# A change to a kernel

A Trainium2 kernel in raw Bass. Each change is traced through the code before it is run; then its result is given, and at the end why.

## The inputs

From the reference program:

~~~python
D_MODEL = 1024
BATCH = 1
SEQ = 256
DEPTH = 2
N_MIXERS = 2
N_POOL_LAYERS = (DEPTH + 1) // 2
N_ATTN_LAYERS = DEPTH // 2
POOL_WINDOWS = (2, 4, 8, 16)
N_POOL_GROUPS = len(POOL_WINDOWS)
POOL_GROUP_DIM = D_MODEL // N_POOL_GROUPS
HEAD_DIM = 64
N_Q_HEADS = D_MODEL // HEAD_DIM
N_KV_HEADS = 4
GQA_GROUP = N_Q_HEADS // N_KV_HEADS
WINDOW = 128
BLOCK = 128
ROPE_THETA = 500000.0
ROT_DIM = HEAD_DIM // 4
D_FF = 2816
LN_EPS = 1e-5
DEEPNORM_ALPHA = (2 * DEPTH) ** 0.25
DEEPNORM_BETA = (8 * DEPTH) ** -0.25
NEG_INF = -1e30
kernel_name = "hybrid_pool_swa_sink_macaron_deepnorm"
_drawn_inputs = setup_inputs
def setup_inputs(seed: int = 0) -> dict:
    key = jax.random.key(seed)
    ks = jax.random.split(key, 16)
    f32 = jnp.float32
    D, F = D_MODEL, D_FF
    QKV = (N_Q_HEADS + 2 * N_KV_HEADS) * HEAD_DIM
    x = jax.random.normal(ks[0], (BATCH, SEQ, D), f32)
    offs = jax.random.randint(ks[1], (BATCH, 1), 0, 1024, dtype=jnp.int32)
    positions = jnp.arange(SEQ, dtype=jnp.int32)[None, :] + offs
    ln_g = 1.0 + 0.02 * jax.random.normal(ks[2], (DEPTH, 3, D), f32)
    ln_b = 0.02 * jax.random.normal(ks[3], (DEPTH, 3, D), f32)
    ffn_w_gate = jax.random.normal(ks[4], (DEPTH, 2, D, F), f32) * D ** -0.5
    ffn_w_up = jax.random.normal(ks[5], (DEPTH, 2, D, F), f32) * D ** -0.5
    ffn_w_down = jax.random.normal(ks[6], (DEPTH, 2, F, D), f32) * (F ** -0.5 * DEEPNORM_BETA)
    pool_w = jax.random.normal(ks[7], (N_POOL_LAYERS, N_POOL_GROUPS, POOL_GROUP_DIM, POOL_GROUP_DIM), f32) * (POOL_GROUP_DIM ** -0.5 * DEEPNORM_BETA)
    pool_b = 0.01 * jax.random.normal(ks[8], (N_POOL_LAYERS, D), f32)
    pool_scale = 1.0 + 0.1 * jax.random.normal(ks[9], (N_POOL_LAYERS, D), f32)
    attn_w_qkv = jax.random.normal(ks[10], (N_ATTN_LAYERS, D, QKV), f32) * D ** -0.5
    attn_b_qkv = 0.01 * jax.random.normal(ks[11], (N_ATTN_LAYERS, QKV), f32)
    attn_sinks = 0.5 * jax.random.normal(ks[12], (N_ATTN_LAYERS, N_Q_HEADS), f32)
    attn_w_o = jax.random.normal(ks[13], (N_ATTN_LAYERS, N_Q_HEADS * HEAD_DIM, D), f32) * ((N_Q_HEADS * HEAD_DIM) ** -0.5 * DEEPNORM_BETA)
    attn_b_o = 0.01 * jax.random.normal(ks[14], (N_ATTN_LAYERS, D), f32)
    return {"x": x, "positions": positions, "ln_g": ln_g, "ln_b": ln_b,
            "ffn_w_gate": ffn_w_gate, "ffn_w_up": ffn_w_up, "ffn_w_down": ffn_w_down,
            "pool_w": pool_w, "pool_b": pool_b, "pool_scale": pool_scale,
            "attn_w_qkv": attn_w_qkv, "attn_b_qkv": attn_b_qkv, "attn_sinks": attn_sinks,
            "attn_w_o": attn_w_o, "attn_b_o": attn_b_o}
def setup_inputs(seed=0):
    import zlib
    import numpy as np
    out = dict(_drawn_inputs(seed))
    spreads = {}
    factors = {'pool_b': 8.0, 'attn_b_qkv': 8.0, 'attn_sinks': 8.0, 'attn_b_o': 8.0}
    for name, (base, spread) in spreads.items():
        noise = np.random.default_rng([zlib.crc32(name.encode()), seed]).standard_normal(out[name].shape)
        drawn = base * np.exp(spread * noise) if base else spread * noise
        out[name] = __import__('jax').numpy.asarray(drawn.astype(out[name].dtype))
    for name, factor in factors.items():
        out[name] = (out[name] * factor).astype(out[name].dtype)
    return out
~~~

## The kernel

This version passes the check below. Parts that the changes do not touch are left out, as marked.

~~~python
import math
from contextlib import ExitStack
import numpy as np
import concourse.bass as bass
from concourse import mybir
P = 128
D = 1024
S = 256
F = 2816
KT = D // P
TT = S // P
UNITS = F // P
# ... lines 13 to 20 left out
GC = D // len(WINDOWS)
ALPHA = 4.0 ** 0.25
EPS = 1e-5
# ... lines 24 to 27 left out
POOL_UNITS = 2
WO_UNITS = 8
RAW_UNITS = 2
# ... lines 31 to 33 left out
D_POOL = UNITS
D_WO = 3 * UNITS + POOL_UNITS
X0 = [-2, UNITS - 4, 2 * UNITS - 6, 3 * UNITS - 8 + QKV_UNITS]
X_QKV = 3 * (UNITS - RAW_UNITS)
G_SLOTS = 2
D_SLOTS = 4
T_EVENT = {1: 1, 2: 2, 3: 3, 4: 4}
FFN_NORM = [0, 2, 3, 5]
FFN_EVENT = [0, 1, 2, 4]
QKV_EVENT = 3
def trunk_kernel(nc, x, positions, ln_g, ln_b, w_gate, w_up, w_down, pool_w, pool_b, pool_scale,
# ... lines 45 to 51 left out
    with ExitStack() as ctx:
        def sb(name, shape, dt=f32):
            return ctx.enter_context(nc.sbuf_tensor(name, shape, dt))
        def sem(name):
            return ctx.enter_context(nc.semaphore(name))
        raw_g = sb("raw_g", [P, 2, 2, 2048])
        raw_d = sb("raw_d", [P, 2, 2, 1024])
        g_hi = sb("g_hi", [P, G_SLOTS, 2048], f32r)
        g_lo = sb("g_lo", [P, G_SLOTS, 2048], f32r)
# ... lines 61 to 64 left out
        hT_hi = sb("hT_hi", [P, D_SLOTS, S], f32r)
        hT_lo = sb("hT_lo", [P, D_SLOTS, S], f32r)
        xn = sb("xn", [P, TT, D])
        ax = sb("ax", [P, TT, D])
# ... lines 69 to 71 left out
        gb = sb("gb", [P, 2, D])
# ... lines 73 to 76 left out
        stats = sb("stats", [P, 2, 6])
        mv = sb("mv", [P, 2, 2])
        rstd = sb("rstd", [P, 2, 2])
# ... lines 80 to 93 left out
        pT = [gb[:, i, :].rearrange("p (b h q) -> p b h q", b=2, h=4) for i in range(2)]
        ps = ctx.enter_context(nc.psum_tensor("ps", [P, 8, 512], f32))
        ACC = [[ps[:, 2 * t + h, :] for h in range(2)] for t in range(TT)]
        WORK = 4
# ... lines 98 to 100 left out
        g_hi_done = sem("g_hi_done")
        g_lo_done = sem("g_lo_done")
# ... lines 103 to 105 left out
        g_used = sem("g_used")
        d_used = sem("d_used")
        silu_done = sem("silu_done")
        hf_done = sem("hf_done")
        h_hi_done = sem("h_hi_done")
# ... lines 111 to 117 stand in the diff
        xf_lo_done = sem("xf_lo_done")
        xf_up_done = sem("xf_up_done")
        x_hi_done = sem("x_hi_done")
        x_lo_done = sem("x_lo_done")
        ax_done = sem("ax_done")
# ... lines 123 to 125 left out
        res_step = sem("res_step")
# ... lines 127 to 140 left out
        order = sem("dve_order")
        qkv_done = sem("qkv_done")
# ... lines 143 to 160 left out
        TASKS = [(g, n) for g in range(NKV) for n in range(TT)]
# ... lines 162 to 164 left out
        def raw_unit(G, half):
            c = raw_g[:, (G // 2) % 2, half, :].rearrange("p (k f) -> p k f", k=KT)
            return c[:, :, (G % 2) * P:(G % 2 + 1) * P]
        def raw_qkv(G, half):
            return raw_g[:, (G // 2) % 2, G % 2, half * 1024:(half + 1) * 1024].rearrange("p (k f) -> p k f", k=KT)
        def g_half(buf, X, half):
            return buf[:, X % G_SLOTS, half * 1024:(half + 1) * 1024].rearrange("p (k f) -> p k f", k=KT)
        def split_unit(f, u):
            return (X_QKV + u, G_QKV + u, raw_qkv) if f is None else (X0[f] + u, G0[f] + u, raw_unit)
# ... lines 174 to 179 stand in the diff
            gate_v = w_gate.rearrange("l i (k p) f -> (l i) p k f", p=P)
            up_v = w_up.rearrange("l i (k p) f -> (l i) p k f", p=P)
            down_v = w_down.rearrange("l i (u p) d -> (l i) p u d", p=P)
            qkv_v = w_qkv[0].rearrange("(k p) c -> p k c", p=P)
            wo_v = w_o[0].rearrange("(u p) d -> p u d", p=P)
            pool_v = pool_w[0].rearrange("g (k p) d -> p k g d", p=P)
            def load_gate_up(f, c, it=0):
                C = G0[f] // 2 + c
                if c == 2:
                    sp.wait_ge(g_used, G0[f] + RAW_UNITS)
                elif c > 2:
                    sp.wait_ge(g_lo_done, 2 * (X0[f] + 2 * c - 2) + 8 * it)
                elif f > 0:
                    sp.wait_ge(g_lo_done, 2 * (X0[f] + 2 * c))
# ... lines 194 to 196 left out
            def load_down(f, c, it=0):
                E = D0[f] // 2 + c
                after(sp, d_lo_done, 2 * (E - 1) + 4 * it)
                for m in range(2):
                    sp.dma_start(raw_d[:, E % 2, m, :], down_v[f, :, bass.ds(2 * c + m + 4 * it, 1), :].rearrange("p a d -> p (a d)")).then_inc(d_in[E % 2], 16)
            def load_d(E, srcs):
                after(sp, d_lo_done, 2 * (E - 1))
                for m, src in enumerate(srcs):
                    dst = raw_d[:, E % 2, m, :]
                    sp.dma_start(dst.rearrange("p (g d) -> p g d", g=4) if len(src.shape) == 3 else dst, src).then_inc(d_in[E % 2], 16)
            first = raw_g[:, 0, :, :].rearrange("p m (k f) -> p m k f", k=KT)
            for t in range(TT):
                sp.dma_start(xn[:, t, :], x[0, t * P:(t + 1) * P, :]).then_inc(x_in[t], 16)
                for m, w in enumerate((gate_v, up_v)):
                    sp.dma_start(first[:, m, :, t * P:(t + 1) * P], w[0, :, :, t * P:(t + 1) * P]).then_inc(unit0_in[m] if t == 0 else g_in[0], 16)
# ... lines 212 to 243 left out
        def _(gp):
            for j in range(HALF):
                gp.memset(invf[:, j:j + 1], float(np.float32(THETA) ** np.float32(-2.0 * j / ROT)))
            gp.memset(mhalf[:, :], -0.5).then_inc(consts, 1)
            gp.memset(kT[:, :, :, :], 0.0).then_inc(kz_done, 1)
            gp.wait_ge(g_used, 4)
            gp.dma_start(band[:, :, :], bands.rearrange("g p c -> p g c")).then_inc(band_in, 16)
            gp.dma_start(aux[:, 0:D], pool_scale[0:1, :].to_broadcast([P, D])).then_inc(aux_in, 16)
            gp.dma_start(aux[:, D:2 * D], pool_b[0:1, :].to_broadcast([P, D])).then_inc(aux_in, 16)
            gp.wait_ge(aux_in, 32)
            gp.tensor_tensor(aux[:, D:2 * D], aux[:, D:2 * D], aux[:, 0:D], ALU.mult).then_inc(bs_done, 1)
            def residual_mult(n, t):
                gp.wait_ge(xn_done, 4 * n + 2 * t + 2)
                gp.tensor_tensor(ax[:, t, :], xn[:, t, :], gb[:, 0, :], ALU.mult).then_inc(res_step, 1)
            def residual_add(step, t):
                gp.wait_ge(res_step, step + 3 + t)
                gp.tensor_tensor(ax[:, t, :], ax[:, t, :], gb[:, 1, :], ALU.add).then_inc(ax_done, 1)
            for n in range(6):
                if n > 0:
                    gp.wait_ge(ax_done, 2 * n + 2)
                if n == 4:
                    gp.wait_ge(oT_ps, len(TASKS))
                gp.dma_start(gb[:, 0, :], ln_g[n // 3, n % 3:n % 3 + 1, :].to_broadcast([P, D])).then_inc(gb_in, 16)
                gp.dma_start(gb[:, 1, :], ln_b[n // 3, n % 3:n % 3 + 1, :].to_broadcast([P, D])).then_inc(gb_in, 16)
                if n == 0:
                    for k in range(POOL_UNITS):
                        raw = raw_d[:, (D_POOL // 2) % 2, k, :]
                        if k == 0:
                            gp.wait_ge(d_in[(D_POOL // 2) % 2], 32 * (D_POOL // 4 + 1))
                        gp.tensor_tensor(raw, raw, aux[:, 0:D], ALU.mult).then_inc(d_scaled, 1)
                    gp.wait_ge(bs_done, 1)
                step = {0: 0, 3: 4}.get(n)
                if step is not None:
                    gp.wait_ge(gb_in, 32 * (n + 1))
                    gp.tensor_scalar(gb[:, :, :], gb[:, :, :], ALPHA, None, ALU.mult).then_inc(res_step, 1)
                    gp.wait_ge(res_step, step + 1)
                    if n == 3:
# ... lines 281 to 299 stand in the diff
                if n == 1:
                    gp.dma_start(aux[:, 0:1536], b_qkv[0:1, :].to_broadcast([P, 1536])).then_inc(aux_in, 16)
                    gp.dma_start(aux[:, 1536:2560], b_o[0:1, :].to_broadcast([P, D])).then_inc(aux_in, 16)
        def attention_act(act, g_split, d_split):
            def wo_split(k):
                d_split(D_WO + k)
# ... lines 306 to 331 left out
            def pT_copy(i):
                if TASKS[i][1] == 0:
                    act.wait_ge(pT_ps, i + 1)
                    if i == 0:
                        act.wait_ge(ax_done, 10)
# ... lines 337 to 371 left out
        def _(act):
            def g_split(f, u, it=0):
                X, G, src = split_unit(f, u)
                act.wait_ge(g_in[(G // 2) % 2], 32 * (G // 4 + 1) + 32 * it)
                after(act, g_used, (G0[f] + u - 3 if f is not None and u < 4 else G - 1) + 4 * it)
                for half in range(2):
                    act.activation(g_half(g_hi, X, half), src(G, half), ACT.Copy).then_inc(g_hi_done, 1)
            def d_split(E, it=0):
                if E == 0:
                    act.wait_ge(unit0_in[2], 16)
                else:
                    act.wait_ge(d_in[(E // 2) % 2], 32 * (E // 4 + 1) + 32 * it)
                after(act, d_used, E - D_SLOTS + 1 + 4 * it)
                act.activation(d_hi[:, E % D_SLOTS, :], raw_d[:, (E // 2) % 2, E % 2, :], ACT.Copy).then_inc(d_hi_done, 1)
            def silu_of(f, u, it=0):
                act.wait_ge(g_used, G0[f] + u + 1 + 4 * it)
                act.activation(silu[:, u % 2, :], ps[:, WORK + u % 2, 0:S], ACT.Silu).then_inc(silu_done, 1)
            def h_hi_of(f, u, it=0):
# ... lines 390 to 400 stand in the diff
                if u + 1 < UNITS:
                    d_split(D0[f] + u + 1, it)
            def channel_major(e):
                for t in range(TT):
                    act.wait_ge(tr_done, 4 * e + 2 * t + 2)
                    bank = ps[:, WORK + 3, :].rearrange("p (k s) -> p k s", k=4)
                    if e == 0:
                        act.activation(xf[:, t, 4:8, :], bank, ACT.Copy).then_inc(xf_up_done, 4)
                    else:
# ... lines 410 to 418 stand in the diff
                for q, ready in enumerate((xf_lo_done, xf_up_done)):
                    act.wait_ge(ready, 8 * e + 4 * t + 4)
                    act.activation(xT_hi[:, 4 * q:4 * q + 4, t * P:(t + 1) * P], xf[:, t, 4 * q:4 * q + 4, :], ACT.Copy).then_inc(x_hi_done, 1)
            act.dma_start(cst[:, 0, :], masks[0]).then_inc(ident_in, 16)
            act.dma_start(lnrow[:, 0, :], ln_g.rearrange("l n (k p) -> (l n k) p", p=P)).then_inc(small_in, 16)
# ... lines 424 to 429 left out
            channel_major(0)
            for f in range(FFNS):
                d_split(D0[f])
# ... lines 433 to 438 left out
                with act.Fori(0, (UNITS - 6) // 4) as it:
                    for u in range(4, 8):
                        unit(f, u, it)
                for u in range(UNITS - 2, UNITS):
                    unit(f, u)
                if f == 0:
                    for k in range(POOL_UNITS):
                        act.wait_ge(d_scaled, k + 1)
                        d_split(D_POOL + k)
                    for c in range(KT // 2):
                        act.wait_ge(u_done, c + 1)
# ... lines 450 to 459 stand in the diff
                    channel_major(QKV_EVENT)
                    attention_act(act, g_split, d_split)
                    g_split(3, RAW_UNITS)
                    channel_major(4)
        def rotary_tables(dve, link):
# ... lines 465 to 467 left out
            for i in range(4):
                grid = 2.0 ** (9 + 11 * i)
                part = math.floor(turn * grid) / grid if i < 3 else float(np.float32(turn))
                parts.append(part)
                turn -= part
            A = [ang[:, i] for i in range(8)]
            magic = 1.5 * 2.0 ** 23
            link(dve.tensor_copy(ang[:, 7, :, 0], pos_i[:, :]))
            link(dve.tensor_tensor(A[0], ang[:, 7, :, 0:1].to_broadcast([P, TT, HALF]),
                                   invf[:, :].rearrange("p (a j) -> p a j", a=1).to_broadcast([P, TT, HALF]), ALU.mult))
# ... lines 478 to 491 left out
        def attention_dve(dve, link, note, g_split, d_split):
# ... lines 493 to 500 left out
            def chunk(c, t):
                dve.wait_ge(qkv_done, 2 * c + t + 1)
                src = ps[:, (2 * c + t) % 4, :]
# ... lines 504 to 518 left out
            def scores(i):
                g, n = TASKS[i]
                s = sc[i % 2]
                if n == 0:
                    dve.wait_ge(s_done, i + 1)
                    after(dve, pT_ps, i - 1)
                    ins = dve.tensor_tensor(s[:, :, :], ps[:, WORK, :].rearrange("p (h j) -> p h j", h=4),
# ... lines 526 to 536 left out
                dve.tensor_scalar(st[:, 1, :], st[:, 5, :], -1.0, None, ALU.mult).then_inc(m_done, 1)
            def probabilities(i):
# ... lines 539 to 542 left out
                dve.tensor_tensor(sc[i % 2][:, :, :], sc[i % 2][:, :, :], st[:, 0, :].rearrange("p (h a) -> p h a", a=1).to_broadcast([P, 4, P]), ALU.mult).then_inc(p_done, 1)
            def pT_masked(i):
                if TASKS[i][1] == 1:
                    dve.wait_ge(pT_ps, i + 1)
                    src = ps[:, WORK + 2, :].rearrange("p (h q) -> p h q", h=4)
                    dve.tensor_tensor(pT[i % 2][:, 1], src, cst[:, 3:4, :].to_broadcast([P, 4, P]), ALU.mult)
                    dve.tensor_tensor(pT[i % 2][:, 0], src, prevT[:, :, :].to_broadcast([P, 4, P]), ALU.mult).then_inc(pT_v, 1)
            def o_lo(i):
# ... lines 551 to 553 left out
                for e, rows in enumerate((slice(0, HD), slice(HD, P))):
                    last = dve.tensor_tensor(xT_lo[rows, 2 * g:2 * g + 2, n * P:(n + 1) * P], bank[rows, :, e, :],
                                             xT_hi[rows, 2 * g:2 * g + 2, n * P:(n + 1) * P].bitcast(f32), ALU.subtract)
                last.then_inc(oT_lo_done, 1)
            dve.wait_ge(sin_done, 1)
            link(dve.tensor_scalar(rot[:, :, 2, :], rot[:, :, 1, :], -1.0, None, ALU.mult))
            dve.wait_ge(aux_in, 64)
            dve.wait_ge(cst_in, 16)
            dve.wait_ge(x_lo_done, 4 * QKV_EVENT + 4)
            link(dve.tensor_scalar(prevT[:, 0, :], cst[:, 3, :], -1.0, 1.0, ALU.mult, ALU.add))
            chunk(0, 0)
            g_split(None, 2)
            chunk(0, 1)
            g_split(None, 3)
# ... lines 568 to 573 stand in the diff
            scores(0)
            for i in range(len(TASKS)):
                probabilities(i)
                if i >= 1:
                    o_lo(i - 1)
# ... lines 579 to 584 left out
                if i >= 2:
                    d_split(D_WO + i)
            o_lo(len(TASKS) - 1)
        @block.vector
        def _(dve):
            count = [0]
            def note(ins):
                count[0] += 1
                ins.then_inc(order, 1)
                return count[0]
            def link(ins):
                dve.wait_ge(order, note(ins))
            def g_split(f, u, it=0, halves=(0, 1)):
# ... lines 598 to 605 stand in the diff
                dve.tensor_tensor(d_lo[:, E % D_SLOTS, :], raw_d[:, (E // 2) % 2, E % 2, :], d_hi[:, E % D_SLOTS, :].bitcast(f32), ALU.subtract).then_inc(d_lo_done, 1)
            def h_of(f, u, it=0):
                dve.wait_ge(silu_done, UNITS * f + u + 1 + 4 * it)
                dve.tensor_tensor(hf[:, u % 2, :], silu[:, u % 2, :], ps[:, WORK + u % 2, S:2 * S], ALU.mult).then_inc(hf_done, 1)
            def h_lo_of(f, u, it=0):
                dve.wait_ge(h_hi_done, UNITS * f + u + 1 + 4 * it)
# ... lines 612 to 622 stand in the diff
                if u + 1 < UNITS:
                    d_split(D0[f] + u + 1, it)
                if f == 0 and u in (2, 3):
                    dve.tensor_scalar(ax[:, u - 2, :], xn[:, u - 2, :], ALPHA, None, ALU.mult).then_inc(ax_done, 1)
# ... lines 627 to 653 stand in the diff
                for h in range(2):
                    dve.scalar_tensor_tensor(xn[:, t, HALVES[h]], xn[:, t, HALVES[h]], mv[:, t, 0:1], gb[:, 0, HALVES[h]],
                                             ALU.subtract, ALU.mult).then_inc(xn_done, 1)
                dve.wait_ge(rstd_done, 2 * n + t + 1)
                for h in range(2):
                    dve.wait_ge(xn_done, 4 * n + 2 * t + h + 1)
                    dve.scalar_tensor_tensor(xn[:, t, HALVES[h]], xn[:, t, HALVES[h]], rstd[:, t, 1:2], gb[:, 1, HALVES[h]],
                                             ALU.mult, ALU.add).then_inc(y_done, 1)
            def channel_major(e, t):
                dve.wait_ge(tr_done, 4 * e + 2 * t + 1)
                bank = ps[:, WORK + 2, :].rearrange("p (k s) -> p k s", k=4)
                if e == 0:
                    dve.tensor_copy(xf[:, t, 0:4, :], bank).then_inc(xf_lo_done, 4)
                else:
                    for k in range(4):
                        dve.tensor_scalar(xf[:, t, k, :], bank[:, k, :], lnT[:, 0, e, k:k + 1], lnT[:, 1, e, k:k + 1], ALU.mult, ALU.add).then_inc(xf_lo_done, 1)
            def x_lo(e, t):
                for q in range(2):
                    dve.wait_ge(x_hi_done, 4 * e + 2 * t + q + 1)
                    at = slice(4 * q, 4 * q + 4), slice(t * P, (t + 1) * P)
                    dve.tensor_tensor(xT_lo[:, at[0], at[1]], xf[:, t, at[0], :], xT_hi[:, at[0], at[1]].bitcast(f32),
                                      ALU.subtract).then_inc(x_lo_done, 1)
            def residual(n, t):
                if t == 0:
                    dve.wait_ge(gb_in, 32 * (n + 1))
                dve.wait_ge(xn_done, 4 * n + 2 * t + 2)
                link(dve.scalar_tensor_tensor(ax[:, t, :], xn[:, t, :], ALPHA, gb[:, 0, :], ALU.mult, ALU.mult))
                dve.scalar_tensor_tensor(ax[:, t, :], gb[:, 1, :], ALPHA, ax[:, t, :], ALU.mult, ALU.add).then_inc(ax_done, 1)
            for t in range(TT):
                channel_major(0, t)
            for t in range(TT):
                x_lo(0, t)
            for f in range(FFNS):
                d_split(D0[f])
                for u in range(4):
# ... lines 689 to 692 left out
                    if f == 0 and u == 2:
                        rotary_tables(dve, link)
                with dve.Fori(0, (UNITS - 6) // 4) as it:
                    for u in range(4, 8):
                        unit(f, u, it)
# ... lines 698 to 736 stand in the diff
        def pool_pe(pe, three):
            pe.wait_ge(band_in, 16)
            pe.wait_ge(hf_done, UNITS)
            for t in range(TT):
                for c in range(KT // 2):
                    for k in (2 * c, 2 * c + 1):
                        b = band[:, k // 2, :]
                        o = ps[:, WORK + c, (k % 2) * S:(k % 2 + 1) * S]
                        if k % 4 == 0:
                            pe.wait_ge(xn_done, 2 * t + k // 4 + 1)
                        if t == 0:
                            last = pe.matmul(o, xn[:, 0, k * P:(k + 1) * P], b[:, 0:S], start=k % 2 == 0, stop=False)
                            if k == 0:
                                last.then_inc(d_used, 1)
                        else:
                            last = pe.matmul(o[:, P:S], xn[:, 1, k * P:(k + 1) * P], b[:, S:S + P], start=False, stop=k % 2 == 1)
                    if t == 1:
                        last.then_inc(u_done, 1)
            for t in range(TT):
                for g in range(len(WINDOWS)):
                    for j in range(2):
                        k, E = 2 * g + j, D_POOL + j
                        if t == 0:
                            pe.wait_ge(u_lo_done, g + 1)
                            if g == 0:
                                pe.wait_ge(d_lo_done, E + 1)
                        tok = slice(t * P, (t + 1) * P)
                        w_hi, w_lo = (b[:, E % D_SLOTS, g * GC:(g + 1) * GC] for b in (d_hi, d_lo))
                        last = three(ACC[t][g // 2][:, (g % 2) * GC:(g % 2 + 1) * GC], xT_hi[:, k, tok], xT_lo[:, k, tok],
# ... lines 766 to 772 stand in the diff
                X = X_QKV + 2 * c + half
                bank = ps[:, (2 * c + t) % 4, :]
                tok = slice(t * P, (t + 1) * P)
                if part != 1:
                    if c == 0:
                        pe.wait_ge(x_hi_done, 4 * e + 2 * t + half + 1)
                    if c == 2 and half == 0:
                        pe.wait_ge(qkv_sb, t + 1)
                    for j in range(4):
                        if t == 0 and j % 2 == 0:
                            pe.wait_ge(g_lo_done, 2 * X + j // 2 + 1)
                        w_hi, w_lo = (b[:, X % G_SLOTS, 512 * j:512 * (j + 1)] for b in (g_hi, g_lo))
                        k = 4 * half + j
                        ins = pe.matmul(bank, xT_hi[:, k, tok], w_hi, start=k == 0, stop=False)
                        if j == 0 and (used or d_counted):
                            ins.then_inc(d_used if d_counted else g_used, 1)
                        pe.matmul(bank, xT_hi[:, k, tok], w_lo, start=False, stop=False)
                if part != 0:
                    if c == 0:
                        pe.wait_ge(x_lo_done, 4 * e + 2 * t + half + 1)
                    for j in range(4):
                        k = 4 * half + j
                        last = pe.matmul(bank, xT_lo[:, k, tok], g_hi[:, X % G_SLOTS, 512 * j:512 * (j + 1)], start=False, stop=k == KT - 1)
                    return last
            def to_channels(c, t, used=False):
# ... lines 798 to 804 left out
                for j in range(4):
                    src = kd[:, t, j, :, :].rearrange("p e d -> p (e d)") if c == 0 else xn[:, t, 512 * (c - 1) + P * j:512 * (c - 1) + P * (j + 1)]
                    last = pe.transpose(ps[:, (2 if c == 2 else WORK + 2) + t, P * j:P * (j + 1)], src, ident)
                    if j == 0 and used:
                        last.then_inc(g_used, 1)
                last.then_inc(qkT_ps, 1)
            def scores(i):
# ... lines 812 to 817 left out
                for h in range(4):
# ... lines 819 to 821 left out
                    last = pe.matmul(o, qT[:, head // 2, n * P:(n + 1) * P], kT[:, g, head % 2, keys], start=True, stop=True)
                last.then_inc(s_done, 1)
            def probs_T(i):
# ... lines 825 to 827 left out
                for h in range(4):
                    last = pe.transpose(ps[:, WORK + 2, P * h:P * (h + 1)], sc[i % 2][:, h, :], ident)
                last.then_inc(pT_ps, 1)
            def values(i):
# ... lines 832 to 837 left out
                v = [vd[:, t, g, :, :].rearrange("p e d -> p (e d)") for t in range(TT)]
                if i == 0:
                    pe.wait_ge(qkT_done, 4)
                if n == 1:
                    ins = pe.matmul(o, v[0], prev, start=True, stop=False)
                    if i == 1:
                        ins.then_inc(g_used, 1)
                pe.matmul(o, v[n], own, start=n == 0, stop=True).then_inc(oT_ps, 1)
            def wo(k, ts=(0, 1)):
                if ts[0] == 0:
                    pe.wait_ge(oT_lo_done, 2 * (k // 2) + (2 if ts[-1] == 1 else 1))
                    if k == 0:
                        pe.wait_ge(qkT_done, 6)
                else:
# ... lines 852 to 864 stand in the diff
            to_channels(0, 0)
            qkv(1, 1, 1).then_inc(qkv_done, 1)
            to_channels(0, 1, used=True)
            to_channels(1, 0)
            qkv(2, 0, 0)
            scores(0)
            to_channels(1, 1)
            qkv(2, 0, 1).then_inc(g_used, 1)
            for i in range(len(TASKS)):
# ... lines 874 to 881 left out
                if i < 2:
                    qkv(2, 1, i).then_inc(qkv_done, 1)
# ... lines 884 to 893 left out
        def _(pe):
            ident = cst[:, 0, :]
            def three(out_, l_hi, l_lo, r_hi, r_lo, start, stop):
# ... lines 897 to 899 left out
            def gate_up_raw(f, u, t, ms=(0, 1)):
                e, G = FFN_EVENT[f], G0[f] + u
                if f > 0 and u == 0 and t == 0 or f == 0 and u == 1 and t == 0 and ms[0] == 0:
                    pe.wait_ge(g_in[(G // 2) % 2], 32 * (G // 4 + 1))
                for m in ms:
                    if f == 0 and u == 0 and t == 0:
                        pe.wait_ge(unit0_in[m], 16)
                    for i, k in enumerate((0, 4, 1, 5, 2, 6, 3, 7) if f > 0 else range(KT)):
                        if m == 0 and u == 0:
                            pe.wait_ge((xf_lo_done, xf_up_done)[k // 4], 8 * e + 4 * t + k % 4 + 1)
                        last = pe.matmul(ps[:, WORK + u % 2, m * S + t * P:m * S + (t + 1) * P], raw_unit(G, m)[:, k, :],
                                         xf[:, t, k, :], start=i == 0, stop=i == KT - 1)
                if t == TT - 1:
                    last.then_inc(g_used, 1)
            def gate_up(f, u, it=0):
                X = X0[f] + u
                pe.wait_ge(g_lo_done, 2 * X + 2 + 8 * it)
                pe.wait_ge(hf_done, UNITS * f + u - 1 + 4 * it)
                for m in range(2):
                    for k in range(KT):
                        if u == RAW_UNITS and m == 0 and k == 0:
                            pe.wait_ge(x_lo_done, 4 * FFN_EVENT[f] + 4)
                        w_hi, w_lo = g_half(g_hi, X, m)[:, k, :], g_half(g_lo, X, m)[:, k, :]
# ... lines 923 to 946 stand in the diff
                for q in range(2):
                    pe.wait_ge(*((xn_done, 4 * e + 2 * t + q + 1) if e > 0 else (x_in[t], 16)))
                    after(pe, (xf_lo_done, xf_up_done)[q], 8 * e + 4 * t)
                    for k in range(4 * q, 4 * q + 4):
                        last = pe.transpose(ps[:, WORK + 2 + q, (k % 4) * P:(k % 4 + 1) * P], xn[:, t, k * P:(k + 1) * P], ident)
                        if k == 0 and used:
                            last.then_inc(d_used, used)
                    last.then_inc(tr_done, 1)
            pe.wait_ge(ident_in, 16)
            for f in range(FFNS):
# ... lines 957 to 964 left out
                if f == 0:
                    pe.wait_ge(small_in, 64)
                    pe.wait_ge(xf_up_done, 8)
                    for a in range(2):
                        last = pe.transpose(ps[:, 7, 48 * a:48 * (a + 1)], lnrow[:, a, :], ident[0:48, 0:48])
                    last.then_inc(lnT_ps, 1)
                ffn_down(f, 0)
                with pe.Fori(0, (UNITS - 6) // 4) as it:
                    for u in range(2, 6):
                        gate_up(f, u, it)
                        ffn_down(f, u - 1, it=it)
                last_u = UNITS - 4
                gate_up(f, last_u)
                ffn_down(f, last_u - 1)
                gate_up(f, last_u + 1)
                ffn_down(f, last_u, (0,))
                gate_up(f, last_u + 2)
                ffn_down(f, last_u + 1, (0,))
                gate_up(f, last_u + 3)
# ... lines 984 to 997 stand in the diff
    full = np.zeros((4, S, S), np.float64)
    for g, win in enumerate(WINDOWS):
        for s in range(S):
            lo = max(s + 1 - win, 0)
            full[g, lo:s + 1, s] = 1.0 / (s + 1 - lo)
# ... lines 1003 to 1008 left out
def kernel(**inputs):
# ... lines 1010 to 1014 left out
    for name, a in named:
        a = np.ascontiguousarray(a)
        arrays[f"in_{name}"] = a
        args.append(nc.dram_tensor(f"in_{name}", a.shape, mybir.dt.from_np(a.dtype), kind="ExternalInput").ap())
    args.append(nc.dram_tensor("out_y", (1, S, D), mybir.dt.float32, kind="ExternalOutput").ap())
# ... lines 1020 to 1022 left out
~~~

## The check

Each version is built for the chip and then run in the instruction-level simulator with its race detector on. The run must end, and the outputs must be finite and agree with the reference within bounds. A version can fail by a data race, a semaphore race, a deadlock, NaN or inf, wrong values, a read of memory that it has not written, or a refusal by the build. The simulator fills memory that was never written with NaN and refuses most reads of bytes that still belong to an earlier tile.

## Change 1, to the kernel above

~~~diff
--- before.py
+++ after.py
@@ -111,7 +111,6 @@
         h_lo_done = sem("h_lo_done")
         acc_done = sem("acc_done")
         stat_done = sem("stat_done")
-        var_done = sem("var_done")
         rstd_done = sem("rstd_done")
         xn_done = sem("xn_done")
         tr_done = sem("tr_done")
@@ -174,6 +173,14 @@
         two_banks = ps[:, WORK:WORK + 2, :].rearrange("p b (h j) -> p (b h) j", h=2)
         rtmp = xf[:, 1, 0:2, :].rearrange("p a (h j) -> p a h j", h=8)
         prevT = xf[:, 1, 2:3, :]
+        def next_split(f, u, it):
+            if 1 <= u < UNITS - 2:
+                return f, u + 2, it
+            if f == 2 and u == UNITS - 2:
+                return None, 0
+            if f < 2 and u == UNITS - 1:
+                return f + 1, RAW_UNITS
+            return None
         block = ctx.enter_context(nc.Block())
         @block.sync
         def _(sp):
@@ -281,19 +288,15 @@
                         gp.wait_ge(aux_in, 64)
                     gp.tensor_tensor(gb[:, 1, :], gb[:, 1, :], aux[:, D:2 * D] if n == 0 else aux[:, 1536:2560], ALU.add).then_inc(res_step, 1)
                     gp.wait_ge(res_step, step + 2)
-                if n == 3:
-                    X, G, src = split_unit(None, 1)
-                    gp.wait_ge(g_hi_done, 2 * X + 1)
-                    gp.wait_ge(g_lo_done, 2 * X)
-                    gp.tensor_tensor(g_half(g_lo, X, 0), src(G, 0), g_half(g_hi, X, 0).bitcast(f32), ALU.subtract).then_inc(g_lo_done, 1)
                 for t in range(TT):
                     gp.wait_ge(stat_done, 2 * n + t + 1)
-                    gp.tensor_scalar(rstd[:, t, 0:1], mv[:, t, 1:2], EPS, None, ALU.add).then_inc(var_done, 1)
-                    gp.wait_ge(var_done, 2 * n + t + 1)
                     gp.tensor_tensor(rstd[:, t, 1:2], rstd[:, t, 0:1], mhalf[:, :], ALU.pow).then_inc(rstd_done, 1)
                     if step is not None and t == 0:
                         residual_mult(n, 0)
-                if step is not None:
+                        if n == 3:
+                            residual_add(step, 0)
+                if n == 0:
+                    gp.wait_ge(xn_done, 4)
                     residual_add(step, 0)
                     residual_mult(n, 1)
                     residual_add(step, 1)
@@ -390,11 +393,12 @@
                 act.wait_ge(hf_done, UNITS * f + u + 1 + 4 * it)
                 act.activation(hT_hi[:, (D0[f] + u) % D_SLOTS, :], hf[:, u % 2, :], ACT.Copy).then_inc(h_hi_done, 1)
             def unit(f, u, it=0):
+                ahead = next_split(f, u, it)
+                if ahead and u == UNITS - 1:
+                    g_split(*ahead)
                 silu_of(f, u, it)
-                if 1 <= u < UNITS - 2:
-                    g_split(f, u + 2, it)
-                elif f == 2 and u == UNITS - 2:
-                    g_split(None, 0)
+                if ahead and u < UNITS - 1:
+                    g_split(*ahead)
                 h_hi_of(f, u, it)
                 if f == 0 and u == 0:
                     g_split(0, RAW_UNITS)
@@ -410,9 +414,9 @@
                         for k in range(4, 8):
                             act.activation(xf[:, t, k, :], bank[:, k - 4, :], ACT.Identity, bias=lnT[:, 1, e, k:k + 1],
                                            scale=lnT[:, 0, e, k:k + 1]).then_inc(xf_up_done, 1)
-                    if e == QKV_EVENT:
+                    if e > 0:
                         x_hi(e, t)
-                if e != QKV_EVENT:
+                if e == 0:
                     for t in range(TT):
                         x_hi(e, t)
             def x_hi(e, t):
@@ -450,10 +454,8 @@
                         for k in (2 * c, 2 * c + 1):
                             last = act.activation(xT_hi[:, k, :], ps[:, WORK + c, (k % 2) * S:(k % 2 + 1) * S], ACT.Copy, scale=lnT[:, 0, 0, k:k + 1])
                         last.then_inc(u_hi_done, 1)
-                    g_split(1, RAW_UNITS)
                     channel_major(1)
                 if f == 1:
-                    g_split(2, RAW_UNITS)
                     channel_major(2)
                 if f == 2:
                     g_split(None, 1)
@@ -568,6 +570,10 @@
             d_split(D_WO)
             d_split(D_WO + 1)
             g_split(None, 4)
+            dve.wait_ge(res_step, 6)
+            dve.wait_ge(ax_done, 9)
+            link(dve.tensor_tensor(ax[:, 1, :], xn[:, 1, :], gb[:, 0, :], ALU.mult))
+            dve.tensor_tensor(ax[:, 1, :], ax[:, 1, :], gb[:, 1, :], ALU.add).then_inc(ax_done, 1)
             chunk(1, 0)
             chunk(1, 1)
             g_split(None, 5)
@@ -598,8 +604,6 @@
                 X, G, src = split_unit(f, u)
                 for half in halves:
                     dve.wait_ge(g_hi_done, 2 * X + half + 1 + 8 * it)
-                    if halves == (1,):
-                        dve.wait_ge(g_lo_done, 2 * X + 1)
                     dve.tensor_tensor(g_half(g_lo, X, half), src(G, half), g_half(g_hi, X, half).bitcast(f32), ALU.subtract).then_inc(g_lo_done, 1)
             def d_split(E, it=0):
                 dve.wait_ge(d_hi_done, E + 1 + 4 * it)
@@ -612,11 +616,12 @@
                 slot = (D0[f] + u) % D_SLOTS
                 dve.tensor_tensor(hT_lo[:, slot, :], hf[:, u % 2, :], hT_hi[:, slot, :].bitcast(f32), ALU.subtract).then_inc(h_lo_done, 1)
             def unit(f, u, it=0):
+                ahead = next_split(f, u, it)
+                if ahead and u == UNITS - 1:
+                    g_split(*ahead)
                 h_of(f, u, it)
-                if 1 <= u < UNITS - 2:
-                    g_split(f, u + 2, it)
-                elif f == 2 and u == UNITS - 2:
-                    g_split(None, 0)
+                if ahead and u < UNITS - 1:
+                    g_split(*ahead)
                 h_lo_of(f, u, it)
                 if f == 0 and u == 0:
                     g_split(0, RAW_UNITS)
@@ -627,27 +632,46 @@
                 elif u in (2, 3):
                     residual(FFN_EVENT[f], u - 2)
             HALVES = [slice(512 * h, 512 * (h + 1)) for h in range(2)]
-            def statistics(n, t, coef, early=None):
-                for h in range(2):
-                    dve.wait_ge(acc_done, 4 * n + 2 * t + h + 1)
-                    link(dve.scalar_tensor_tensor(xn[:, t, HALVES[h]], ACC[t][h], coef, ax[:, t, HALVES[h]], ALU.mult, ALU.add))
-                    last = dve.bn_stats(stats[:, h, :], xn[:, t, HALVES[h]])
-                    if h == 0:
-                        note(last)
-                        if early:
-                            early()
-                link(last)
-                dve.bn_aggr(mv[:, t, :], stats[:, :, :].rearrange("p a b -> p (a b)")).then_inc(stat_done, 1)
-            def normalise(n, t, coef, filler=None, early=None):
-                statistics(n, t, coef, early)
-                if filler:
-                    filler(t)
+            def residual_sum(n, t, h, coef):
+                dve.wait_ge(acc_done, 4 * n + 2 * t + h + 1)
+                return note(dve.scalar_tensor_tensor(xn[:, t, HALVES[h]], ACC[t][h], coef, ax[:, t, HALVES[h]], ALU.mult, ALU.add))
+            def half_statistics(t, h, summed):
+                dve.wait_ge(order, summed)
+                return note(dve.bn_stats(stats[:, h, :], xn[:, t, HALVES[h]]))
+            def variance(t, counted):
+                dve.wait_ge(order, counted)
+                link(dve.bn_aggr(mv[:, t, :], stats[:, :, :].rearrange("p a b -> p (a b)")))
+                dve.tensor_scalar(rstd[:, t, 0:1], mv[:, t, 1:2], EPS, None, ALU.add).then_inc(stat_done, 1)
+            def normalise(n, t):
                 dve.wait_ge(rstd_done, 2 * n + t + 1)
                 for h in range(2):
                     dve.tensor_scalar(xn[:, t, HALVES[h]], xn[:, t, HALVES[h]], mv[:, t, 0:1], rstd[:, t, 1:2],
                                       ALU.subtract, ALU.mult).then_inc(xn_done, 1)
+            def layer_norm(n, coef, e=None, ready=None, filler=None):
+                if ready:
+                    ready(0)
+                half_statistics(0, 0, residual_sum(n, 0, 0, coef))
+                variance(0, half_statistics(0, 1, residual_sum(n, 0, 1, coef)))
+                if ready:
+                    ready(1)
+                first = residual_sum(n, 1, 0, coef)
+                normalise(n, 0)
+                if e is not None:
+                    channel_major(e, 0)
+                half_statistics(1, 0, first)
+                variance(1, half_statistics(1, 1, residual_sum(n, 1, 1, coef)))
+                if filler:
+                    filler()
+                normalise(n, 1)
+                if e is not None:
+                    channel_major(e, 1)
+                    for t in range(TT):
+                        x_lo(e, t)
             def normalise_out(n, t, coef):
-                statistics(n, t, coef)
+                sums = [residual_sum(n, t, 0, coef)]
+                half_statistics(t, 0, sums[0])
+                sums.append(residual_sum(n, t, 1, coef))
+                variance(t, half_statistics(t, 1, sums[1]))
                 if t == 0:
                     dve.wait_ge(gb_in, 32 * (n + 1))
                 dve.wait_ge(stat_done, 2 * n + t + 1)
@@ -698,39 +722,24 @@
                 for u in range(UNITS - 2, UNITS):
                     unit(f, u)
                 if f == 0:
-                    for t in range(TT):
-                        normalise(0, t, 0.5, filler=lambda t: d_split(D_POOL + t))
+                    layer_norm(0, 0.5)
+                    for j in range(POOL_UNITS):
+                        d_split(D_POOL + j)
                     for c in range(KT // 2):
                         dve.wait_ge(u_hi_done, c + 1)
                         for k in (2 * c, 2 * c + 1):
                             last = dve.scalar_tensor_tensor(xT_lo[:, k, :], ps[:, WORK + c, (k % 2) * S:(k % 2 + 1) * S], lnT[:, 0, 0, k:k + 1],
                                                             xT_hi[:, k, :].bitcast(f32), ALU.mult, ALU.subtract)
                         last.then_inc(u_lo_done, 1)
-                    for t in range(TT):
-                        dve.wait_ge(ax_done, 2 + t + 1)
-                        normalise(1, t, 1.0, filler=lambda t: g_split(1, RAW_UNITS, halves=(t,)))
-                        channel_major(1, t)
-                    for t in range(TT):
-                        x_lo(1, t)
+                    layer_norm(1, 1.0, 1, ready=lambda t: dve.wait_ge(ax_done, 2 + t + 1))
                 elif f == 1:
-                    for t in range(TT):
-                        normalise(2, t, 0.5, filler=lambda t: g_split(2, RAW_UNITS, halves=(t,)))
-                        channel_major(2, t)
-                    for t in range(TT):
-                        x_lo(2, t)
+                    layer_norm(2, 0.5, 2)
                 elif f == 2:
-                    normalise(3, 0, 0.5, filler=lambda t: g_split(None, 1, halves=(1,)))
-                    channel_major(QKV_EVENT, 0)
-                    normalise(3, 1, 0.5, early=lambda: x_lo(QKV_EVENT, 0))
-                    channel_major(QKV_EVENT, 1)
-                    x_lo(QKV_EVENT, 1)
+                    g_split(None, 1, halves=(0,))
+                    layer_norm(3, 0.5, QKV_EVENT, filler=lambda: g_split(None, 1, halves=(1,)))
                     attention_dve(dve, link, note, g_split, d_split)
-                    for t in range(TT):
-                        dve.wait_ge(ax_done, 8 + t + 1)
-                        normalise(4, t, 1.0, filler=lambda t: g_split(3, RAW_UNITS, halves=(t,)))
-                        channel_major(4, t)
-                    for t in range(TT):
-                        x_lo(4, t)
+                    layer_norm(4, 1.0, 4, ready=lambda t: dve.wait_ge(ax_done, 8 + t + 1))
+                    g_split(3, RAW_UNITS)
                 else:
                     for t in range(TT):
                         normalise_out(5, t, 0.5)
@@ -766,7 +775,7 @@
                                      w_hi, w_lo, j == 0, j == 1)
                     if g % 2 == 1:
                         last.then_inc(acc_done, 1)
-        def attention_pe(pe, three, down, transposes, rest_of_ffn):
+        def attention_pe(pe, three, down, transposes):
             ident = cst[:, 0, :]
             e = QKV_EVENT
             def qkv(c, half, t, used=False, part=None, d_counted=False):
@@ -852,13 +861,15 @@
                     pe.wait_ge(oT_lo_done, 2 * (k // 2) + 2)
                 down(D_WO + k, xT_hi[:, k, :], xT_lo[:, k, :], ts, k == 0, k == WO_UNITS - 1)
             transposes(e, 0)
-            rest_of_ffn()
-            qkv(0, 0, 0, d_counted=True)
+            qkv(0, 0, 0, part=0, d_counted=True)
             qkv(0, 1, 0, part=0)
+            qkv(0, 0, 0, part=1)
+            qkv(0, 1, 0, part=1).then_inc(qkv_done, 1)
             transposes(e, 1)
-            qkv(0, 1, 0, part=1).then_inc(qkv_done, 1)
-            qkv(0, 0, 1).then_inc(g_used, 1)
-            qkv(0, 1, 1).then_inc(qkv_done, 1)
+            qkv(0, 0, 1, part=0)
+            qkv(0, 1, 1, part=0)
+            qkv(0, 0, 1, part=1).then_inc(g_used, 1)
+            qkv(0, 1, 1, part=1).then_inc(qkv_done, 1)
             qkv(1, 0, 0, used=True)
             qkv(1, 0, 1).then_inc(g_used, 1)
             qkv(1, 1, 0).then_inc(qkv_done, 1)
@@ -923,24 +934,24 @@
                         last = three(ps[:, WORK + u % 2, m * S:(m + 1) * S], w_hi, w_lo,
                                      xT_hi[:, k, :], xT_lo[:, k, :], k == 0, k == KT - 1)
                 last.then_inc(g_used, 1)
-            def down(E, l_hi, l_lo, ts, first, final, it=0):
+            def down(E, l_hi, l_lo, ts, first, final, it=0, hs=(0, 1)):
                 if ts[0] == 0:
                     pe.wait_ge(d_lo_done, E + 1 + 4 * it)
                 for t in ts:
-                    for h in range(2):
+                    for h in hs:
                         w_hi, w_lo = (b[:, E % D_SLOTS, 512 * h:512 * (h + 1)] for b in (d_hi, d_lo))
                         tok = slice(t * P, (t + 1) * P)
                         last = three(ACC[t][h], l_hi[:, tok], l_lo[:, tok], w_hi, w_lo, first, final)
                         if final:
                             last.then_inc(acc_done, 1)
-                if not final and ts[-1] == TT - 1:
+                if not final and ts[-1] == TT - 1 and hs[-1] == 1:
                     last.then_inc(d_used, 1)
-            def ffn_down(f, u, ts=(0, 1), it=0):
+            def ffn_down(f, u, ts=(0, 1), it=0, hs=(0, 1)):
                 if ts[0] == 0:
                     pe.wait_ge(h_lo_done, UNITS * f + u + 1 + 4 * it)
                 E = D0[f] + u
                 final = u == UNITS - 1
-                down(E, hT_hi[:, E % D_SLOTS, :], hT_lo[:, E % D_SLOTS, :], ts, u == 0, final, it)
+                down(E, hT_hi[:, E % D_SLOTS, :], hT_lo[:, E % D_SLOTS, :], ts, u == 0, final, it, hs)
             def transposes(e, t, used=0):
                 if e == 1:
                     pe.wait_ge(lnT_done, 1)
@@ -984,14 +995,13 @@
                 ffn_down(f, last_u + 2, (0,))
                 ffn_down(f, last_u, (1,))
                 ffn_down(f, last_u + 3, (0,))
-                ffn_down(f, last_u + 1, (1,))
-                ffn_down(f, last_u + 2, (1,))
-                if f != 2:
-                    ffn_down(f, last_u + 3, (1,))
+                for h in range(2):
+                    for u in range(last_u + 1, UNITS):
+                        ffn_down(f, u, (1,), hs=(h,))
                 if f == 0:
                     pool_pe(pe, three)
                 if f == 2:
-                    attention_pe(pe, three, down, transposes, lambda: ffn_down(2, UNITS - 1, (1,)))
+                    attention_pe(pe, three, down, transposes)
 _INS = ["x", "positions", "ln_g", "ln_b", "ffn_w_gate", "ffn_w_up", "ffn_w_down", "pool_w", "pool_b", "pool_scale",
         "attn_w_qkv", "attn_b_qkv", "attn_sinks", "attn_w_o", "attn_b_o"]
 def pool_bands():
~~~

### Trace

1. The hunks, in order.
   - `var_done` is dropped, and `next_split` is added.
   - Pool: the g_lo half for QKV unit 1 is removed. The EPS add is removed, so `pow` reads `rstd[:, t, 0:1]`. At n == 3 only token tile 0 of `ax` is done on Pool.
   - ACT and DVE `unit`: the g split of (f+1, unit 2) moves to u == 21, ahead of silu.
   - ACT `channel_major`: `x_hi` comes per t for every e > 0. The late g_splits of f = 0 and 1 are removed.
   - `attention_dve`: two tensor_tensor on `ax[:, 1, :]`.
   - DVE: `normalise` is rebuilt as `layer_norm`, with x_lo at its end.
   - PE attention: `rest_of_ffn` is removed and qkv chunk 0 is reordered into parts.
   - PE: `down` gains `hs`, and the tail of ffn_down is split by h.

2. Does the new split at u == 21 reuse a live slot? For f = 0 it gives X = X0[1]+2 = 18+2 = 20, slot 0, last held by X = 18 (unit 20). ACT waits `after(act, g_used, G0[f] + u - 3 ...)` = 22+2-3 = 21 (taking G0[1] as 22, one count per unit), which gate_up of unit 20 raises. The raw chunk loads once `g_lo_done` reaches 2*(18+2) = 40, that is X = 0..19, all split by unit 19. DVE waits g_hi_done 2*20+1. The slot is free and the inputs arrive.

3. Does `down` with `hs` keep its counts? last_u = 18, so the tail runs u = 19, 20, 21 at h = 0 and then at h = 1, t = 1. `d_used` fires for 19 and 20 only at hs[-1] == 1. `acc_done` gets 1 and 2 from t = 0, then 3 and 4 in the order h = 0, h = 1, matching `4 * n + 2 * t + h + 1`. Each bank still starts at u = 0 and ends at u = 21.

4. Same-engine reads in `layer_norm`. The Trainium skill says the DRAIN after every DVE op does not make a read-after-write safe, so each one needs a semaphore wait or an explicit drain. residual_sum notes count c, and `dve.wait_ge(order, summed)` precedes bn_stats. bn_aggr waits for the count of the second bn_stats, and the EPS add follows `link`. `stats` is rewritten for t = 1 only after the linked bn_aggr of t = 0. The EPS add raises stat_done, on which Pool's pow waits. Nothing is open there.

5. Pool at n = 0: res_step goes 1, 2, then mult(0) 3, mult(1) 4. The adds wait for 3 and 4, with xn_done 4 in between. ax_done reaches 4. At n = 3: scale 5, add 6, mult(3,0) 7 after xn_done 14, then the add waits for 7 and raises ax_done to 9. stat_done 8 does not depend on Pool, so Pool's t = 1 pow follows.

6. DVE's new `ax[:, 1, :]` pair reads xn[:, 1], which normalise(3, 1) wrote, and waits only for `res_step` 6 and `ax_done` 9. Is xn ordered? Before it stands `dve.wait_ge(x_lo_done, 4 * QKV_EVENT + 4)` = 16. x_lo needs x_hi_done 16, which needs transposes that waited for xn_done 16. Ordered, and gb is final at res_step 6. The link covers the second instruction, whose increment makes ax_done 10, the value ACT waits for before writing pT over gb.

7. PE attention in its new order: transposes(3, 0); qkv(0,0,0) part 0; qkv(0,1,0) part 0; qkv(0,0,0) part 1; qkv(0,1,0) part 1; only then transposes(3, 1). Are the waits satisfiable?
   - transposes(3, 0) needs xn_done 13 and 14, from normalise(3, 0), and raises tr_done from 12 to 14.
   - Part 0 needs x_hi_done 13 and 14. ACT gives them per t from xf_lo_done and xf_up_done, fed by DVE channel_major(3, 0) (tr_done 13) and ACT (tr_done 14).
   - Part 0 of half 1 needs g_lo_done for X = 61, that is 123 and 124. DVE gives 123 before layer_norm and 124 in the filler, after variance(1).
   - Part 1 with c == 0 runs `pe.wait_ge(x_lo_done, 4 * e + 2 * t + half + 1)` = 13.

8. Who raises x_lo_done to 13? Events 0, 1 and 2 give four each, so 12. The thirteenth is the first subtraction of x_lo(3, 0). The old code passed it as `early=lambda: x_lo(QKV_EVENT, 0)` inside normalise(3, 1), before channel_major(3, 1). The new `layer_norm` has:
   `normalise(n, 1)`, then `channel_major(e, 1)`, then `for t in range(TT): x_lo(e, t)`.
   So both x_lo calls for e = 3 stand behind channel_major(3, 1).

9. channel_major(3, 1) on DVE begins with `dve.wait_ge(tr_done, 4 * e + 2 * t + 1)` = 12+2+1 = 15. tr_done 15 comes only from transposes(3, 1), the third increment of the event (`last.then_inc(tr_done, 1)`, two per call). The lnT transposes raise lnT_ps, and pool_pe raises none of it.

10. Can another queue break the loop? PE waits for x_lo_done 13 before it issues transposes(3, 1). DVE waits for tr_done 15 before it issues x_lo(3, 0). ACT's x_hi(3, 0) is complete and ACT then waits for tr_done 16. Pool has finished both pow operations and has no printed increment of either semaphore. Each engine takes its own stream in program order, so the wait for x_lo_done on PE is not bypassed. The cycle holds on every schedule: PE at x_lo_done >= 13 with value 12, DVE at tr_done >= 15 with value 14.

11. Do events 1, 2 and 4 have the same cycle? For e = 1 and 2 the FFN code raises raw gate_up from xf, which waits for xf_lo_done and xf_up_done, and the x_lo_done wait is only at u == RAW_UNITS, `4 * FFN_EVENT[f] + 4`. Lines 957 to 964, where the transposes are placed, are left out, but no printed wait there asks for x_lo of t = 0 alone. The fault is specific to event 3.

12. Remaining: qkv t = 1 writes bank 1 after x_hi_done 15, past residual_sum's read of it. g_used after qkv(0,0,1) part 1 covers every read of slot 0. g_split(3, RAW_UNITS) on DVE after layer_norm(4) waits on ACT's g_hi, which ACT issues before channel_major(4). These are sound.

13. Weighing: no earlier race or wrong value was found in the printed lines, and the loop between PE and DVE at the QKV event is certain. The forecast is a deadlock at event 3, with PE waiting for x_lo of the first token tile and DVE waiting for the transposes of the second.

Verdict before the run: it deadlocks (chance of passing: 3 in 100).

### Result

The version deadlocked.

~~~text
DeadlockException: Deadlock detected!
simulate(): machine quiescent with 36 timeline(s) still parked — deadlock:
  core 0 I-1008: parked on SemWait { wait: SyncWait { sync_type: semaphore, id: 122, ant_name: Some("tr_done"), wait_mode: sem_ge_imm, wait_value: Some(16), wait_reg: None }, receive_overhead_ns: 8 }
  core 0 I-1984: parked on SemWait { wait: SyncWait { sync_type: semaphore, id: 122, ant_name: Some("tr_done"), wait_mode: sem_ge_imm, wait_value: Some(15), wait_reg: None }, receive_overhead_ns: 7 }
[cut]
~~~

## Trying a fix

Steps 8 to 10 found this loop. The two printed waits are `tr_done` 16, ACT's `channel_major(3, 1)`, and 15, DVE's; the cut hides PE's line. DVE must supply `x_lo(3, 0)` before waiting for 15; other events need no such order and keep theirs.

~~~diff
--- before.py
+++ after.py
@@ -664,7 +664,9 @@
                     filler()
                 normalise(n, 1)
+                if e == QKV_EVENT:
+                    x_lo(e, 0)
                 if e is not None:
                     channel_major(e, 1)
-                    for t in range(TT):
+                    for t in range(1 if e == QKV_EVENT else 0, TT):
                         x_lo(e, t)
             def normalise_out(n, t, coef):
~~~

`x_lo(3, 0)` waits for `x_hi_done` 13 and 14, which need only `tr_done` up to 14, so DVE raises `x_lo_done` to 14 before it waits for 15. PE then passes both part 1 calls and issues `transposes(3, 1)`. The total stays 16, and the old `xT_lo` readers finished before `acc_done`. The risk is a race in the reordered attention or layer norm that the deadlock hid; the printed counts show none. Chance of passing: 85 in 100.

The patched version passed the check.

The run confirms that the loop at event 3 is gone, and the check found nothing behind it; the patched version was not run on a chip. The patch cures the fault. It gives up the grouping of both `x_lo` calls at the end of `layer_norm`, for event 3 only. "DVE must supply" is too strong: PE could issue `transposes(e, 1)` ahead of `qkv(0, 0, 0, part=1)`. "other events need no such order" rested partly on left-out lines.

## Why change 1 failed

The deciding rule comes from the code: each engine issues its own stream in order, and no other printed instruction raises either semaphore. Before the change, `early=lambda: x_lo(QKV_EVENT, 0)` ran between the two halves of tile 1's statistics, ahead of `channel_major(QKV_EVENT, 1)`. PE already waited for `x_lo_done` 13 ahead of `transposes(e, 1)`, since the old `qkv(0, 0, 0, d_counted=True)` runs both parts. So the move of `x_lo(3, 0)` behind `channel_major(3, 1)` closes the loop even with PE's old order; the new order adds only a wait for 14.

A chip would hang too: the Trainium skill's page on debugging hangs lists unsatisfiable semaphore waits as a cause (not run).

The trace in hindsight. Steps 7 to 10 decided it, and they hold. Step 5 is false where it says "stat_done 8 does not depend on Pool". DVE issues `normalise(n, 0)` before `variance(1, ...)`, and it waits for `rstd_done` 2*3+0+1 = 7, which Pool's first `pow` raises. No cycle follows, because that `pow` precedes Pool's wait for 8. Step 11 rests partly on left-out lines for where the transposes stand, and step 2 takes `G0[1]` as 22 and the helper `after` unseen. The pass of the patched version settles in the simulator the doubts about the split at u == 21, `hs`, and the `ax` pair on DVE, all of which it keeps; no run tested one of these hunks alone.

To carry over. When a callback is dropped while per-tile DVE work is folded into a shared helper, list what it incremented. Then check that no other engine waits for that count before issuing what the helper itself waits for ahead of that increment.
